# A change to a kernel

A Trainium2 kernel in raw Bass. Each change is traced through the code before it is run; then its result is given, and at the end why.

## The inputs

From the reference program:

~~~python
D_MODEL = 1024
BATCH = 1
SEQ = 256
DEPTH = 1
DEC_BATCH = 8
DEC_SEQ = 8
PAST_LEN = 2048
PAGE_SIZE = 128
MIX_WIDTH = D_MODEL
RET_WIDTH = MIX_WIDTH // 2
RET_HEADS = 4
RET_HEAD_DIM = RET_WIDTH // RET_HEADS
MLSTM_WIDTH = MIX_WIDTH - RET_WIDTH
MLSTM_HEADS = 4
MLSTM_HEAD_DIM = MLSTM_WIDTH // MLSTM_HEADS
CONV_WIDTH = 4
CHUNK = 128
ROPE_BASE = 10000.0
N_EXPERTS = 32
TOP_K = 4
D_FF = D_MODEL
SWIGLU_LIMIT = 7.0
SWIGLU_ALPHA = 1.702
EXPERT_BLOCK = 128
N_MOD = 6
EPS = 1e-6
PROJ_SIZES = (RET_WIDTH, RET_WIDTH, RET_WIDTH, RET_WIDTH, 2 * MLSTM_WIDTH, MLSTM_WIDTH, MLSTM_WIDTH, MLSTM_HEADS, MLSTM_HEADS)
PROJ_COLS = sum(PROJ_SIZES)
kernel_name = 'hybrid_retention_mlstm_moe_step'
_drawn_inputs = setup_inputs
def setup_inputs(seed: int = 0) -> dict:
    key = jax.random.key(seed)
    ks = iter(jax.random.split(key, 32))
    f32 = jnp.float32
    def nrm(shape, scale):
        return jax.random.normal(next(ks), shape, f32) * scale
    return {
        'x_prompt': nrm((BATCH, SEQ, D_MODEL), 1.0),
        'x_sample': nrm((DEC_BATCH, DEC_SEQ, D_MODEL), 1.0),
        'c_prompt': nrm((BATCH, D_MODEL), 1.0),
        'c_sample': nrm((DEC_BATCH, D_MODEL), 1.0),
        'state_ret': nrm((DEPTH, DEC_BATCH, RET_HEADS, RET_HEAD_DIM, RET_HEAD_DIM), 0.5),
        'state_mlstm_c': nrm((DEPTH, DEC_BATCH, MLSTM_HEADS, MLSTM_HEAD_DIM, MLSTM_HEAD_DIM), 0.5),
        'state_mlstm_n': nrm((DEPTH, DEC_BATCH, MLSTM_HEADS, MLSTM_HEAD_DIM), 0.5),
        'state_mlstm_m': nrm((DEPTH, DEC_BATCH, MLSTM_HEADS), 1.0),
        'state_conv': nrm((DEPTH, DEC_BATCH, CONV_WIDTH - 1, 2 * MLSTM_WIDTH), 1.0),
        'w_mod': nrm((DEPTH, D_MODEL, N_MOD * D_MODEL), 0.5 * D_MODEL ** -0.5),
        'b_mod': nrm((DEPTH, N_MOD * D_MODEL), 0.02),
        'g_mix': 1.0 + nrm((DEPTH, D_MODEL), 0.02),
        'g_ffn': 1.0 + nrm((DEPTH, D_MODEL), 0.02),
        'w_in': nrm((DEPTH, D_MODEL, PROJ_COLS), D_MODEL ** -0.5),
        'b_igate': nrm((DEPTH, MLSTM_HEADS), 0.1),
        'b_fgate': jnp.linspace(3.0, 6.0, MLSTM_HEADS, dtype=f32)[None, :] + nrm((DEPTH, MLSTM_HEADS), 0.1),
        'w_conv': nrm((DEPTH, CONV_WIDTH, 2 * MLSTM_WIDTH), CONV_WIDTH ** -0.5),
        'b_conv': nrm((DEPTH, 2 * MLSTM_WIDTH), 0.02),
        'g_ret': 1.0 + nrm((DEPTH, RET_HEADS, RET_HEAD_DIM), 0.02),
        'g_mlstm': 1.0 + nrm((DEPTH, MLSTM_HEADS, MLSTM_HEAD_DIM), 0.02),
        'w_out': nrm((DEPTH, MIX_WIDTH, D_MODEL), MIX_WIDTH ** -0.5),
        'w_router': nrm((DEPTH, D_MODEL, N_EXPERTS), D_MODEL ** -0.5),
        'b_router': nrm((DEPTH, N_EXPERTS), 0.01),
        'w_up': nrm((DEPTH, N_EXPERTS, D_MODEL, 2 * D_FF), D_MODEL ** -0.5),
        'b_up': nrm((DEPTH, N_EXPERTS, 2 * D_FF), 0.02),
        'w_down': nrm((DEPTH, N_EXPERTS, D_FF, D_MODEL), D_FF ** -0.5),
        'b_down': nrm((DEPTH, N_EXPERTS, D_MODEL), 0.02),
        'g_final': 1.0 + nrm((D_MODEL,), 0.02),
    }
def setup_inputs(seed=0):
    import zlib
    import numpy as np
    out = dict(_drawn_inputs(seed))
    spreads = {}
    factors = {'g_ffn': 3.414,
     'g_ret': 7.69,
     'g_mlstm': 8.0,
     'b_router': 5.831,
     'b_up': 8.0,
     'b_down': 33.583,
     'g_final': 9.349}
    for name, (base, spread) in spreads.items():
        noise = np.random.default_rng([zlib.crc32(name.encode()), seed]).standard_normal(out[name].shape)
        drawn = base * np.exp(spread * noise) if base else spread * noise
        out[name] = __import__('jax').numpy.asarray(drawn.astype(out[name].dtype))
    for name, factor in factors.items():
        out[name] = (out[name] * factor).astype(out[name].dtype)
    return out
~~~

## The kernel

This version passes the check below. Parts that the changes do not touch are left out, as marked.

~~~python
import numpy as np
import concourse.bass as bass
from concourse import mybir
from contextlib import ExitStack
D = 1024
KD = D // 128
SEQ, NSEQ, TS = 256, 8, 8
NTOK = SEQ + NSEQ * TS
NT = 3
ROWS = [128, 128, 64]
H = 4
HD = 128
NE = 32
# ... lines 14 to 17 left out
BIG_BLOCK = 128
SIZES = (32, 64, 96, 128)
ROUNDS = -(-NTOK // BIG_BLOCK)
SLOT = 4096
def log_gamma():
    return np.log1p(-np.exp2(-5.0 - np.arange(H, dtype=np.float32))).astype(np.float32)
def constant_tables():
# ... lines 25 to 53 left out
    t["slots"] = np.tile(np.arange(1, ROUNDS * 128 + 1, dtype=f), (128, 1))
# ... lines 55 to 57 left out
def gate_selectors():
    s = np.zeros((128, 4, NTOK), np.float32)
    cond = np.concatenate([np.zeros(SEQ, int), 1 + np.arange(NSEQ * TS) // TS])
    for t in range(4):
        s[32 * t + cond, t, np.arange(NTOK)] = 1
    return s.reshape(128, 4 * NTOK)
def build(nc, a):
    F32, BF, I32, U32 = mybir.dt.float32, mybir.dt.bfloat16, mybir.dt.int32, mybir.dt.uint32
    ALU, ACT, AX = mybir.AluOpType, mybir.ActivationFunctionType, mybir.AxisListType
    X = AX.X
# ... lines 68 to 70 left out
    with ctx:
        WORDS = 53200
        mem = ctx.enter_context(nc.sbuf_tensor("mem", [128, WORDS], F32))
        psum = ctx.enter_context(nc.psum_tensor("psum", [128, 8, 512], F32))
        def at(off, *shape):
            n = int(np.prod(shape))
            assert off + n <= WORDS, (off, shape)
            v = mem[:, off:off + n]
            if len(shape) == 1:
                return v
            names = "abcd"[:len(shape)]
            return v.rearrange(f"p ({' '.join(names)}) -> p {' '.join(names)}",
                               **{k: s for k, s in zip(names, shape)})
        def at_bf(off, *shape):
            n = int(np.prod(shape))
            v = mem[:, off:off + n // 2].bitcast(BF)
# ... lines 87 to 93 left out
        cursor = [6 * SLOT]
        def take(n):
            o = cursor[0]
            cursor[0] += n
            assert cursor[0] <= WORDS, cursor[0]
            return o
        const_off = {}
        C0 = cursor[0]
        for k, v in tabs.items():
            const_off[k] = take(v.shape[1])
        CW = cursor[0] - C0
# ... lines 105 to 109 left out
        cT_off = take(KD * 32)
        cT = at(cT_off, KD, 32)
        P = at_bf(cT_off, NT, 128); bsel = at_bf(cT_off + 192, 128)
        parT = at(take(KD * 32), KD, 32)
        coefA_off = take(KD * 9)
        coefA = at(coefA_off, KD, 9)
        tri_bf = at_bf(coefA_off, 128)
        coefF = at(take(KD * 9), KD, 9)
        stat = at(take(160), 160)
        gt = {k: at(take(NT * H), NT, H) for k in
              ("ipre", "fpre", "fabs", "b", "g", "M", "mt", "mprev", "wint", "expm", "wk", "btot", "mlast")}
        igf = at(take(16), 16)
        m0all = at(take(32), NSEQ, H)
        m0tok = at(take(4), 4)
        cdec = at(take(64), 2, 32)
        nT = at(take(64), 2, 32)
        wg_off = take(KD * 8)
        wg = at(wg_off, KD, 8)
        ones_bf = at_bf(wg_off, 128)
        wr = at(take(KD * NE), KD, NE)
        selS = at(take(4 * 64), 4, 64)
        pos = at(take(NT * 33), NT, 33)
# ... lines 132 to 140 stand in the diff
        idx8 = mem[:, cursor[0]:cursor[0] + 24].bitcast(U32).rearrange("p (t k) -> p t k", t=NT)
        take(24)
        idxf = at(take(24), NT, 8)
        nmax = at(take(4), 4)
        logit = at(take(96), NT, 32)
        pexp = at(take(96), NT, 32)
        ss = at(take(12), 12)
        halves = at(take(4), 4)
        rs = at(take(8), 8)
        B0 = cursor[0]
        o = B0
        hT = at(o, KD, NTOK)
        comb = at(o + 1532, H, HD + 1)
        nrm = at(o + 2048, H, 128)
        xg = at(o, KD, 128)
        Pg = at(o + 1024, NT, 128); G = at(o + 1408, NTOK)
        o += KD * NTOK
        modr = at(o, 12, 128)
        yd = at(o, 2, 512)
        gateA_p = at(o, D); gateA_s = at(o + D, 512)
        o += 1536
        modT = at(o, 48, 9); o += 432
        rk = at(o, NT, 512); rv = at(o + 1536, NT, 512); yfin = at(o, NT, D); prow = at(o + 1536, D)
        acc = yfin; o += 3072
        mo = at(o, NT, 512); rg = at(o + 1536, NT, 512); xin = at(o, NT, D)
        h2p = at_bf(o, 3, NT, D); o += 3072
        rq = at(o, NT, 512); crow = at(o, D); o += 1536
        gateF_p = at(o, D); gateF_s = at(o + D, D)
        gnorm = at(o + 2 * D, 512)
# ... lines 170 to 172 left out
        qkT = at(o, KD, NTOK); o += KD * NTOK
        rT = at(o, KD, NTOK); xnT = rT; o += KD * NTOK
        x2 = at(o5, NT, D)
        lgT = at(o5 + 6144, NTOK)
# ... lines 177 to 179 left out
        actT = at(o5 + 6144, KD, 128); bparts = at_bf(o5 + 7168, 3 * D)
# ... lines 181 to 190 left out
        vmask0 = at(o, NSEQ, HD); convrow = at(o, D); lgTm = at(o, NTOK); o += 1024
# ... lines 192 to 210 left out
        def S(name):
            if name not in sems:
                sems[name] = ctx.enter_context(nc.semaphore(name))
            return sems[name]
        loaded = [S(f"slot{c}_loaded") for c in range(6)]
        used = [S(f"slot{c}_used") for c in range(6)]
        UP, DOWN = 8, 4
        PIECES = UP + DOWN
# ... lines 219 to 222 left out
        def by_size(eng, count, f):
            if count is None:
                f(SIZES[3])
                return
            with eng.If(count <= SIZES[1]):
                with eng.If(count <= SIZES[0]):
                    f(SIZES[0])
                with eng.Else():
                    f(SIZES[1])
                eng.nop()
            with eng.Else():
                with eng.If(count <= SIZES[2]):
                    f(SIZES[2])
                with eng.Else():
                    f(SIZES[3])
                eng.nop()
        def flat(bank0, n):
            return psum[:, bank0:bank0 + -(-n // 512), :].rearrange("p b n -> p (b n)")[:, 0:n]
        def rows_of(t):
            return flat(2 if t < 2 else 6, D)
        def chained(eng, name):
            n = [0]
            def step(ins):
                n[0] += 1
                ins.then_inc(S(name), 1)
                eng.wait_ge(S(name), n[0])
# ... lines 249 to 289 left out
        def _(sp):
            sp.dma_start(crow[0:1, :], a["c_prompt"]).then_inc(S("c_in"), 16)
            sp.dma_start(crow[1:9, :], a["c_sample"]).then_inc(S("c_in"), 16)
            sp.dma_start(ident, a["tables"][:, 0:128]).then_inc(S("tables_in"), 16)
            for n in range(3):
                sp.dma_start(slot8(n), chunk_source(CH[n])).then_inc(loaded[n], 16)
            sp.dma_start(xin[:, 0:2, :], a["x_prompt"][0].rearrange("(t p) d -> p t d", p=128)).then_inc(S("x_in"), 16)
            sp.dma_start(xin[0:64, 2, :], a["x_sample"].rearrange("b t d -> (b t) d")).then_inc(S("x_in"), 16)
            for n in range(3, NCH):
                if n == 6:
                    sp.dma_start(at(C0 + 128, CW - 128), a["tables"][:, 128:CW]).then_inc(S("more_tables_in"), 16)
                    selectors = a["selectors"].rearrange("p (u t) -> p u t", u=4)
                    sp.dma_start(selP, selectors[:, :, 0:128]).then_inc(S("sel_in"), 16)
                    sp.dma_start(selS, selectors[:, :, SEQ:NTOK]).then_inc(S("sel_in"), 16)
                if n >= 4:
                    sp.wait_ge(used[n % 4], n // 4)
                sp.dma_start(slot8(n % 4), chunk_source(CH[n])).then_inc(loaded[n % 4], 16)
            def load_state(i):
                src = a["state_mlstm_c"] if i >= H else a["state_ret"]
                sp.dma_start(S0(i)[:, :, 0:HD], src[0][:, i % H].rearrange("b d e -> d b e"))\
                    .then_inc(S(f"S0_in{i}"), 16)
            for c in (2, 3):
                sp.wait_ge(used[c], USES[c])
            for i in range(2, 2 * H):
                load_state(i)
            sp.wait_ge(S("mod_biased"), 12)
            sp.wait_ge(S("projected"), Q["gateA_s"] + 1)
            load_state(0)
            load_state(1)
            def expert_piece(e, c):
                if c < UP:
                    src = a["w_up"][0][e, 128 * c:128 * c + 128, :]
                    dst = piece_slot(c, 2 * D)
                else:
                    src = a["w_down"][0][e, 256 * (c - UP):256 * (c - UP) + 256, :].rearrange("(p h) n -> p h n", h=2)
                    dst = piece_slot(c, 2, D)
                sp.dma_start(dst, src).then_inc(piece_in[c], 16)
            for i in range(2 * H):
                sp.wait_ge(S("carriedS"), i + 1)
                dst = a["c_s"] if i >= H else a["ret_s"]
                sp.dma_start(dst[0][:, i % H].rearrange("b d e -> d b e"), S0(i)[:, :, 0:HD]).then_inc(S("S0_out"), 16)
            sp.wait_ge(S("S0_out"), 16 * 2 * H)
            for c in (2, 3, 4, 5, 0, 1):
                if c < 4:
                    sp.wait_ge(used[c], USES[c])
                elif c == 5:
                    sp.wait_ge(S("y_ready"), len(GROUPS))
                    sp.wait_ge(S("state_out"), 16 * STORES)
                expert_piece(0, 2 * c)
                expert_piece(0, 2 * c + 1)
            with sp.Fori(1, NE) as e:
                for c in range(PIECES):
# ... lines 342 to 348 stand in the diff
                        for c in range(PIECES):
                            sp.wait_ge(piece_done[c], r * NE + e)
                            expert_piece(e, c)
            with sp.Else():
                sp.nop()
            sp.wait_ge(S("y_out"), 16 * 2)
            sp.wait_ge(S("state_out"), 16 * STORES)
        @block.tensor
        def _(pe):
            def bank_free(q):
                if q >= BANKS:
                    pe.wait_ge(S("evacuated"), q - BANKS + 1)
            def take_chunk(n):
                pe.wait_ge(loaded[n % 4], 16 * (n // 4 + 1))
                return slot8(n % 4)
            pe.wait_ge(S("tables_in"), 16)
# ... lines 365 to 453 left out
            for n in range(4, 20):
# ... lines 455 to 461 left out
                if name.startswith("mqk"):
                    for m in range(4):
                        q = Q[f"{name}_{m}"]
                        bank_free(q)
                        for k in range(KD):
                            last = pe.matmul(psum[:, q % BANKS, 0:NTOK], w[:, k, 128 * m:128 * m + 128], hT[:, k, :],
# ... lines 468 to 495 left out
                if name == "mqk1":
# ... lines 497 to 499 left out
                    for k in range(KD):
                        last = pe.matmul(psum[0:8, q % BANKS, 0:NTOK], wg[:, k, :], hT[:, k, :],
# ... lines 502 to 529 left out
                if name == "rv":
                    for h in range(2 * H):
                        src = (rq, rk)[h // H]
# ... lines 533 to 535 left out
                        for t in range(NT):
                            last = pe.transpose(psum[:, q % BANKS, tok(t)],
                                                src[0:ROWS[t], t, 128 * (h % H):128 * (h % H) + 128],
# ... lines 539 to 544 left out
            def scores(g):
                kind, t = GROUPS[g]
                n = ROWS[t]
                src = qkT if kind else rT
                if g >= 2:
                    pe.wait_ge(S("sT_ready"), g - 1)
                for h in range(H):
                    last = pe.matmul(psum[0:n, score_bank(g), n * h:n * h + n], src[:, H + h, tok(t)],
                                     src[:, h, tok(t)], start=True, stop=True)
                last.then_inc(S("scored"), 1)
            scores(0)
            for g, (kind, t) in enumerate(GROUPS):
                n = ROWS[t]
                w = HD + kind
                src = qkT if kind else rT
# ... lines 560 to 571 left out
                if t < 2:
                    if t == 1:
                        pe.wait_ge(S("carried"), kind + 1)
                        for h in range(H):
                            last = pe.matmul(psum[0:n, 3 + h // 2, 129 * (h % 2):129 * (h % 2) + w],
                                             src[:, h, tok(t)], Cst[:, kind, h, 0:w], start=True, stop=True)
# ... lines 578 to 643 left out
            def turn_normed(t):
# ... lines 645 to 648 left out
                for k in range(KD):
                    last = pe.transpose(flat(0, D)[:, 128 * k:128 * k + n], yfin[0:n, t, 128 * k:128 * k + 128],
# ... lines 651 to 733 left out
            def gather(i, count):
# ... lines 735 to 740 left out
                                                 h2p[:, part, t, 128 * k:128 * k + 128], P[:, t, 0:slots],
                                                 start=(part == 0 and t == 0), stop=(part == 2 and t == NT - 1))
                    last.then_inc(S("gathered"), 1)
                if count is None:
                    products(128)
                    return
                with pe.If(count <= 64):
                    products(64)
                with pe.Else():
                    products(128)
            def up_products(slots, weights):
                if slots in (32, 96):
                    w = weights.rearrange("p (l n) -> p l n", l=2)
                    return [(psum[32 * q:32 * q + 32, g, :], slice(32 * g, 32 * g + 32), w[:, :, 256 * q:256 * q + 256])
                            for g in range(slots // 32) for q in range(4)]
                if slots == 64:
                    return [(psum[64 * q:64 * q + 64, lin, :], slice(0, 64),
# ... lines 758 to 769 stand in the diff
                last.then_inc(S("up_done"), 1)
            def turn_activations(it, slots):
                pe.wait_ge(S("act_ready"), it + 1)
                for j in range(KD * slots // 128):
                    last = pe.transpose(flat(0, D)[:, 128 * j:128 * j + 128],
                                        gt_.rearrange("p u (w i h) -> p u w h i", w=2, h=2)[:, j // 4, j // 2 % 2, j % 2, :],
                                        ident)
                last.then_inc(S("act_turned"), 1)
            def down(it, slots):
                tiles = 1 if slots == 96 else 128 // slots
                pieces = KD // tiles
                for u in range(2):
                    pe.matmul(psum[0:slots, 6 + u, :], bsel[:, 0:slots],
                              bparts[:, 2 * D + 512 * u:2 * D + 512 * u + 512], start=True, stop=False)
                pe.wait_ge(S("actT_ready"), it + 1)
                last = [None] * DOWN
                for j in range(pieces):
                    for u in range(2):
                        for q in range(tiles):
                            piece = q * pieces + j
                            c = piece // 2
                            if slots == 96:
                                turned = actT.rearrange("p j s -> p (j s)")[:, 0:8 * slots] \
                                    .rearrange("p (j s) -> p j s", j=KD)[:, piece, :]
                            else:
                                turned = actT[:, j, slots * q:slots * q + slots]
                            if last[c] is None:
                                pe.wait_ge(piece_in[UP + c], 16 * (it + 1))
                            last[c] = pe.matmul(psum[slots * q:slots * q + slots, 6 + u, :], turned,
                                                piece_slot(UP + c, 2, D)[:, piece % 2, 512 * u:512 * u + 512],
                                                start=(j == 0 and q > 0), stop=(j == pieces - 1))
                for c in range(DOWN):
# ... lines 802 to 839 stand in the diff
            with pe.Fori(0, NE) as e:
# ... lines 841 to 855 stand in the diff
                             (prow[5:6, :], a["g_mix"]), (prow[6:7, :], a["g_ffn"]),
                             (prow[7:31, :], a["state_conv"][0].rearrange("b j n -> (b j) n"))):
                act.dma_start(dst, src).then_inc(S("params_in"), 16)
            act.dma_start(nrow[0:32, :], a["state_mlstm_n"][0].rearrange("b h d -> (b h) d")).then_inc(S("nstate_in"), 16)
            act.wait_ge(S("c_in"), 32)
            act.activation(crow[0:9, :], crow[0:9, :], ACT.Silu).then_inc(S("c_silu"), 1)
            def bank(q, n=128):
                return psum[0:n, q % BANKS, :]
            def evac(name, pairs):
                act.wait_ge(S("projected"), Q[name] + 1)
                for dst, src in pairs[:-1]:
                    act.copy(dst, src)
                act.copy(*pairs[-1]).then_inc(S("evacuated"), 1)
            def bq(name):
                return Q[name] % BANKS
            act.wait_ge(S("zeroed"), 1)
            evac("c", [(cT[:, :, 0:9], psum[:, 0, 0:256].rearrange("p (k c) -> p k c", k=KD)[:, :, 0:9])])
            for t in range(4):
                src = a["b_mod"][0].rearrange("(n t j) -> t n j", t=4, j=128)[t]
                act.dma_start(bmod[32 * t:32 * t + 32, :, :], src.partition_broadcast(32)).then_inc(S("bmod_in"), 16)
# ... lines 876 to 885 left out
            def evac_modT(n):
                src = psum[:, bq(f"modT{n}"), 0:128].rearrange("p (t c) -> p t c", t=4)[:, :, 0:9]
                evac(f"modT{n}", [(modT[:, 4 * n:4 * n + 4, :], src)])
# ... lines 889 to 891 left out
            junk = at(o5, D)
# ... lines 893 to 903 left out
            for k in range(KD):
                evac(f"xnT{k}", [(xnT[:, k, :], psum[:, bq(f"xnT{k}"), 0:NTOK])])
# ... lines 906 to 919 left out
            for n in range(4, 20):
# ... lines 921 to 923 left out
                elif name.startswith("mqk"):
                    for m in range(4):
                        k = 4 * int(name[3:]) + m
                        p = psum[:, bq(f"{name}_{m}"), :]
                        evac(f"{name}_{m}", [(xpp[:, k, 3:], p[:, 0:SEQ]),
                                             (xps[:, k, :, 3:], p[:, SEQ:NTOK].rearrange("p (b t) -> p b t", b=NSEQ))])
                else:
                    for t in range(NT):
# ... lines 932 to 938 left out
                        if t < 2:
                            src = psum[:, b, :]
                            if name == "mv":
                                src = src.rearrange("p (h e) -> p h e", h=4)
                            evac(f"{name}_{t}", [(dst(128, 0, 512), src)])
                        else:
                            pairs = []
                            for u in range(2):
                                src = psum[64 * u:64 * u + 64, b, 0:256]
                                if name == "mv":
                                    src = src.rearrange("p (h e) -> p h e", h=2)
                                pairs.append((dst(64, 256 * u, 256 * u + 256), src))
                            evac(f"{name}_{t}", pairs)
                if name == "mqk1":
                    evac("gates", [(lgTm[0:8, :], psum[0:8, bq("gates"), 0:NTOK])])
# ... lines 954 to 968 left out
                if name == "rv":
                    for h in range(2 * H):
                        evac(f"rT{h}", [(rT[:, h, :], psum[:, bq(f"rT{h}"), 0:NTOK])])
                    decays(0)
                if name == "mo":
                    for m in (6, 7, 8, 9):
                        evac_modT(m)
                    for u in range(2):
                        evac(f"gateF_p{u}", [(gateF_p[:, 512 * u:512 * u + 512], bank(Q[f"gateF_p{u}"]))])
# ... lines 978 to 1015 left out
            for k in range(KD):
                act.wait_ge(S("proj2"), k + 1)
                act.copy(hT[:, k, :], psum[:, k % 6, 0:NTOK]).then_inc(S("evac2"), 1)
# ... lines 1019 to 1027 left out
            def take_part(t, part):
                n = ROWS[t]
                if part == 0:
                    act.wait_ge(S("h2_rows"), t + 1)
                    src = rows_of(t)[0:n]
                else:
                    act.wait_ge(S(f"rest{part - 1}"), t + 1)
                    src = yfin[0:n, t, :]
                act.copy(h2p[0:n, part, t, :], src).then_inc(S(f"part{part}"), 1)
# ... lines 1037 to 1056 left out
            def copy_gathered(i, count):
                def copy(slots):
                    act.wait_ge(S("gathered"), i + 1)
                    act.copy(xg[:, :, 0:slots], flat(4, D).rearrange("p (k s) -> p k s", k=KD)[:, :, 0:slots])\
                       .then_inc(S("xg_ready"), 1)
                if count is None:
                    copy(128)
                    return
                with act.If(count <= 64):
# ... lines 1066 to 1068 left out
            def expert(r, e, it, count, count_next):
                ig = r * (NE + 1) + e
                def sigmoid(slots):
                    n = 8 * slots
                    act.wait_ge(S("gate_ready"), it + 1)
                    act.activation(sg.rearrange("p u n -> p (u n)")[:, 0:n], gt_.rearrange("p u n -> p (u n)")[:, 0:n],
                                   ACT.Sigmoid, scale=1.702).then_inc(S("sig_ready"), 1)
                def turned(slots):
                    n = 8 * slots
                    act.wait_ge(S("act_turned"), it + 1)
                    if slots == 96:
                        by_piece = actT.rearrange("p j s -> p (j s)")[:, 0:n] \
                            .rearrange("p (q h g s) -> p h g q s", q=4, h=2, g=3)
                        by_turn = flat(0, n).rearrange("p (g h q s) -> p h g q s", g=3, h=2, q=4)
# ... lines 1083 to 1085 left out
                    act.copy(actT.rearrange("p j s -> p (j s)")[:, 0:n], flat(0, n)).then_inc(S("actT_ready"), 1)
                by_size(act, count, sigmoid)
                copy_gathered(ig + 1, count_next)
                by_size(act, count, turned)
                act.wait_ge(S("Pg_turned"), it + 1)
                act.wait_ge(S("scattered"), 3 * it + 3)
                act.copy(G, psum[:, 2, 0:NTOK]).then_inc(S("G_ready"), 1)
                for c in range(UP, PIECES):
                    act.wait_ge(piece_done[c], it + 1)
                act.copy(yd.rearrange("p u n -> p (u n)"), flat(6, D)).then_inc(S("y_copied"), 1)
            act.wait_ge(S("P_zero"), 1)
            act.wait_ge(S("yd_zero"), 1)
            act.nop().then_inc(S("G_ready"), 1)
            act.nop().then_inc(S("y_copied"), 1)
            copy_gathered(0, None)
            act.wait_ge(S("counts_ready"), 1)
            with act.Fori(0, NE) as e:
# ... lines 1103 to 1109 stand in the diff
                    with act.Fori(0, NE) as e:
                        expert(r, e, r * NE + e, None, None)
            with act.Else():
                act.nop()
            act.dma_start(gfin.rearrange("p u n -> p (u n)"), a["g_final"].partition_broadcast(128)).then_inc(S("gfin_in"), 16)
            for t in range(NT):
                act.wait_ge(S("x3_ready"), t + 1)
                act.wait_ge(S("squares"), 9 + t)
                act.activation(gt_.rearrange("p u n -> p (u n)")[0:ROWS[t], :], x2[0:ROWS[t], t, :], ACT.Square,
                               accum_out=ss[0:ROWS[t], t:t + 1]).then_inc(S("squares"), 1)
            act.wait_ge(S("y_final"), 2)
            act.dma_start(a["y_prompt"][0].rearrange("(t p) d -> p t d", p=128), x2[:, 0:2, :]).then_inc(S("y_out"), 16)
            act.wait_ge(S("y_final"), 3)
            act.dma_start(a["y_sample"].rearrange("b t d -> (b t) d"), x2[0:64, 2, :]).then_inc(S("y_out"), 16)
            act.wait_ge(S("y_out"), 32)
            act.wait_ge(S("state_out"), 16 * STORES)
            act.wait_ge(S("conv_out"), 32)
        @block.gpsimd
        def _(pool):
# ... lines 1129 to 1140 left out
            def rstd(out, src, scale):
                step(pool.tensor_scalar(out, src, scale, EPS, ALU.mult, ALU.add))
                return pool.tensor_tensor(out, out, halves[0:out.shape[0], 0:out.shape[1]], ALU.pow)
            def mod_bias(n):
                pool.wait_ge(S("evacuated"), Q[f"mod{n}"] + 1)
                pool.tensor_tensor(modr[:, n, :], modr[:, n, :], bmod[:, n, :], ALU.add).then_inc(S("mod_biased"), 1)
# ... lines 1147 to 1150 left out
            rstd(rs[:, 0:3], ss[:, 0:3], 1.0 / D).then_inc(S("rstd_ready"), 1)
# ... lines 1152 to 1184 left out
            def mask_queries(i):
                q = (qkT if i >= H else rT)[:, i % H, SEQ:NTOK].rearrange("p (b t) -> p b t", b=NSEQ)
# ... lines 1187 to 1236 left out
            def row_rstd(t):
# ... lines 1238 to 1240 left out
                step(pool.tensor_scalar(r, ss[0:n, 3 + 2 * t:4 + 2 * t], ss[0:n, 4 + 2 * t:5 + 2 * t], 1.0 / D,
                                        ALU.add, ALU.mult))
                step(pool.tensor_scalar(r, r, EPS, None, ALU.add))
                pool.tensor_tensor(r, r, halves[0:n, 0:1], ALU.pow).then_inc(S("rstd_ready"), 1)
                pool.wait_ge(S("rstd_ready"), 2 + t)
            for t in range(NT):
                row_rstd(t)
            pool.wait_ge(S("h2_rows"), NT)
            pool.memset(G, 0.0)
            pool.wait_ge(S("residual"), 6)
            pool.memset(yd, 0.0).then_inc(S("yd_zero"), 1)
            def expert(r, e, it):
                pool.wait_ge(piece_done[UP], it + 1)
                pick_bias(e + 1)
            def pick_bias(e):
                col = bass.ds(e, 1) if not isinstance(e, int) else slice(e, e + 1)
                pool.tensor_copy(bsel, K("biasrow")[:, col].to_broadcast([128, 128])).then_inc(S("bsel_ready"), 1)
            pool.wait_ge(S("bparts_in"), 16 * 12)
            pick_bias(0)
# ... lines 1260 to 1266 stand in the diff
                        expert(r, e, r * NE + e)
            with pool.Else():
                pool.nop()
            for t in range(NT):
                pool.wait_ge(S("squares"), 10 + t)
                n = ROWS[t]
                rstd(rs[0:n, t:t + 1], ss[0:n, t:t + 1], 1.0 / D).then_inc(S("rstd3"), 1)
        @block.vector
        def _(dve):
            step = chained(dve, "dve_step")
            TT, TSC, STT = dve.tensor_tensor, dve.tensor_scalar, dve.scalar_tensor_tensor
            dve.wait_ge(S("rstd_ready"), 1)
            for t in range(NT):
                TSC(xin[0:ROWS[t], t, :], xin[0:ROWS[t], t, :], rs[0:ROWS[t], t:t + 1], None, ALU.mult)\
                    .then_inc(S("xn_ready"), 1)
            def modulate(src, coef, n0, g_row, sem):
                step(STT(coef, modT[:, n0 + 8:n0 + 16, :], 1.0,
                         parT[:, :, g_row:g_row + 1].to_broadcast([128, KD, 9]), ALU.add, ALU.mult))
                for k in range(KD):
                    TSC(hT[:, k, 0:SEQ], src[:, k, 0:SEQ], coef[:, k, 0:1], modT[:, n0 + k, 0:1], ALU.mult, ALU.add)
                def seqs(v):
                    return v[:, :, SEQ:NTOK].rearrange("p k (b t) -> p k b t", b=NSEQ)
                def cols(v):
                    return v.unsqueeze(3).to_broadcast([128, KD, NSEQ, TS])
                step(TT(seqs(hT), seqs(src), cols(coef[:, :, 1:9]), ALU.mult))
                TT(seqs(hT), seqs(hT), cols(modT[:, n0:n0 + 8, 1:9]), ALU.add).then_inc(S(sem), 1)
# ... lines 1293 to 1296 left out
            for j in range(4):
                for k in range(KD):
                    wj = parT[:, k, j:j + 1]
                    outs = (qkT[:, k, 0:SEQ], qkT[:, k, SEQ:NTOK].rearrange("p (b t) -> p b t", b=NSEQ))
                    ins = (xpp[:, k, j:j + SEQ], xps[:, k, :, j:j + TS])
                    for y, x in zip(outs, ins):
                        if j == 0:
                            last = TSC(y, x, wj, parT[:, k, 4:5], ALU.mult, ALU.add)
                        else:
                            last = STT(y, x, wj, y, ALU.mult, ALU.add)
# ... lines 1307 to 1313 left out
            for m, (name, z) in enumerate((("rq", rq), ("rk", rk))):
                for t in range(NT):
# ... lines 1316 to 1325 left out
                    last = TT(v[:, :, 1, :], ta[0:n, :, 1, :], tb[0:n, :, 1, :], ALU.add)
# ... lines 1327 to 1332 left out
            TT(gt["ipre"], gtok[:, :, 0:4], igf[:, 0:4].unsqueeze(1).to_broadcast([128, NT, H]), ALU.add)
            step(TT(gt["fpre"], gtok[:, :, 4:8], igf[:, 4:8].unsqueeze(1).to_broadcast([128, NT, H]), ALU.add))
            STT(gt["fabs"], gt["fpre"], -1.0, gt["fpre"], ALU.mult, ALU.max).then_inc(S("fabs_ready"), 1)
            dve.wait_ge(S("fexp"), 1)
            TSC(gt["fabs"], gt["fabs"], 1.0, None, ALU.add).then_inc(S("fabs_ready"), 1)
# ... lines 1338 to 1348 left out
            for t in range(NT):
# ... lines 1350 to 1352 left out
                if t == 1:
                    TT(gt["mprev"][:, 1, :], gt["mlast"][:, 0, :], gt["btot"][:, 0, :], ALU.add)
# ... lines 1355 to 1360 left out
                step(TT(tbv, psum[0:n, 6, 0:H * n].rearrange("p (h j) -> p h j", h=H),
                        mask[0:n, 0:n].unsqueeze(1).to_broadcast([n, H, n]), ALU.add))
                step(dve.reduce_max(M_[0:n, t, :], tbv, X))
                step(TT(M_[0:n, t, :], M_[0:n, t, :], gt["mprev"][0:n, t, :], ALU.max))
                TT(gt["mt"][0:n, t, :], b_[0:n, t, :], M_[0:n, t, :], ALU.add)
# ... lines 1366 to 1405 left out
            step(dve.reduce_sum(gt["wk"][0:64, 2, :], Wm[0:64, 2, :, TS - 1:64:TS], X))
# ... lines 1407 to 1413 left out
            def carry(g):
# ... lines 1415 to 1417 left out
                def carry_prompt():
# ... lines 1419 to 1424 left out
                    for h in range(H):
                        dec = float(np.exp(lg[h] * np.float32(128))) if kind == 0 else cdec[:, 0, h:h + 1]
                        last = STT(Cst[:, kind, h, 0:w], Cst[:, kind, h, 0:w], dec,
                                   psum[:, 5 + h // 2, 129 * (h % 2):129 * (h % 2) + w], ALU.mult, ALU.add)
                    last.then_inc(S("carried"), 1)
                def carry_samples():
                    for h in range(H):
# ... lines 1432 to 1435 left out
                        if kind == 0:
                            dec = float(np.exp(lg[h] * np.float32(TS)))
                            last = STT(s0, s0, dec, ps, ALU.mult, ALU.add)
                        else:
                            for b in range(NSEQ):
                                STT(s0[:, b, :], s0[:, b, :], cdec[:, 1, H * b + h:H * b + h + 1], ps[:, b, :],
                                    ALU.mult, ALU.add)
# ... lines 1443 to 1445 left out
                            last = TT(nh(1), nh(1), psum[:, 0, NSEQ * h:NSEQ * h + NSEQ], ALU.add)
                        last.then_inc(S("carriedS"), 1)
                carry_prompt() if t < 2 else carry_samples()
            def combine(g):
# ... lines 1450 to 1456 left out
                else:
# ... lines 1458 to 1461 left out
                    TT(cv, cv, pair_view(1, n, w), ALU.add).then_inc(S("combined"), 1)
# ... lines 1463 to 1511 left out
            step(STT(coefF, modT[:, 32:40, :], 1.0, parT[:, :, 6:7].to_broadcast([128, KD, 9]), ALU.add, ALU.mult))
            step(dve.memset(pos, 0.0))
            dve.wait_ge(S("x2_in"), 32)
            def residual(t, u):
# ... lines 1516 to 1526 left out
                TT(xs, xs, gated, ALU.add).then_inc(S("residual"), 1)
# ... lines 1528 to 1531 left out
            def modulate_tile(t):
                dve.wait_ge(S("xn2_turned"), t + 1)
                src = flat(0, D).rearrange("p (k s) -> p k s", k=KD)
                if t < 2:
                    for k in range(KD):
                        last = TSC(hT[:, k, tok(t)], src[:, k, :], coefF[:, k, 0:1], modT[:, 24 + k, 0:1],
                                   ALU.mult, ALU.add)
# ... lines 1539 to 1544 left out
                dst = seqs(hT[:, :, SEQ:NTOK])
                step(TT(dst, seqs(src[:, :, 0:64]), cols(coefF[:, :, 1:9]), ALU.mult))
                TT(dst, dst, cols(modT[:, 24:32, 1:9]), ALU.add).then_inc(S("h2_ready"), 1)
# ... lines 1548 to 1555 left out
            def choose(t):
                n = ROWS[t]
                dve.wait_ge(S("logits"), t + 1)
                TT(logit[0:n, t, :], psum[0:n, 5, 32 * t:32 * t + 32], brout[0:n, :], ALU.add)\
# ... lines 1560 to 1570 left out
                for k in range(4):
                    if k == 0:
                        last = TSC(route[0:n, t, :], K("eidx")[0:n, :], idxf[0:n, t, 0:1], None, ALU.is_equal)
                    else:
                        last = STT(route[0:n, t, :], K("eidx")[0:n, :], idxf[0:n, t, k:k + 1], route[0:n, t, :],
                                   ALU.is_equal, ALU.add)
# ... lines 1577 to 1615 left out
            def expert(r, e, it, count):
                ig = r * (NE + 1) + e
                one_hot(r, e + 1, ig + 1)
# ... lines 1619 to 1626 left out
                    last.then_inc(S("Pg_ready"), 1)
                def swiglu(slots):
                    n = 8 * slots
                    g_, s_, l_ = (v.rearrange("p u n -> p (u n)")[:, 0:n] for v in (gt_, sg, li))
                    gate_in = flat(0, n)
                    lin_in = psum[:, 0, 256:512] if slots == 32 else flat(slots // 64, n)
                    if slots == 96:
                        g_, s_, l_ = (v.rearrange("p (g n) -> p g n", g=3) for v in (g_, s_, l_))
                        gate_in = psum[:, 0:3, 0:256]
                        lin_in = psum[:, 0:3, 256:512]
                    dve.wait_ge(S("up_done"), it + 1)
                    TSC(g_, gate_in, 7.0, None, ALU.min).then_inc(S("gate_ready"), 1)
                    TSC(l_, lin_in, 7.0, -7.0, ALU.min, ALU.max).then_inc(S("lin_clipped"), 1)
                    dve.wait_ge(S("lin_clipped"), it + 1)
                    dve.wait_ge(S("gate_ready"), it + 1)
                    STT(l_, l_, 1.0, g_, ALU.add, ALU.mult).then_inc(S("lin_gated"), 1)
                    dve.wait_ge(S("lin_gated"), it + 1)
# ... lines 1644 to 1658 stand in the diff
                for t in range(NT):
                    n = ROWS[t]
                    gate = gateF_p if t < 2 else gateF_s[0:64]
                    finish_step(TT(acc[0:n, t, :], acc[0:n, t, :], gate, ALU.mult))
                    finish_step(TT(x2[0:n, t, :], x2[0:n, t, :], acc[0:n, t, :], ALU.add))
                for t in range(NT):
# ... lines 1665 to 1671 stand in the diff
                            cols = slice(512 * u, 512 * u + 512)
                            last = TT(acc[0:64, 2, cols], psum[64 * u:64 * u + 64, 3, :], gateF_s[0:64, cols], ALU.mult)
                        finish_step(last)
                    TT(x2[0:n, t, :], x2[0:n, t, :], acc[0:n, t, :], ALU.add).then_inc(S("x3_ready"), 1)
            one_hot(0, 0, 0)
            leave_rest(2, 0)
# ... lines 1678 to 1684 stand in the diff
                n = ROWS[t]
                step(TT(pexp[0:n, t, :], pexp[0:n, t, :], route[0:n, t, :], ALU.mult))
                step(dve.reduce_sum(nmax[0:n, t:t + 1], pexp[0:n, t, :], X))
                step(dve.reciprocal(nmax[0:n, t:t + 1], nmax[0:n, t:t + 1]))
                step(TSC(gate[0:n, t, 0:NE], pexp[0:n, t, :], nmax[0:n, t:t + 1], None, ALU.mult))
            for part in range(3):
                dve.wait_ge(S(f"part{part}"), NT)
            dve.memset(acc, 0.0).then_inc(S("added"), 1)
            dve.wait_ge(S("added"), 1)
# ... lines 1694 to 1700 stand in the diff
                    with dve.Fori(0, NE) as e:
                        expert(r, e, r * NE + e, None)
                finish(NE * ROUNDS)
            with dve.Else():
                finish(NE)
            dve.wait_ge(S("gfin_in"), 16)
            for t in range(NT):
                n = ROWS[t]
                dve.wait_ge(S("rstd3"), t + 1)
                STT(x2[0:n, t, :], x2[0:n, t, :], rs[0:n, t:t + 1], gfin.rearrange("p u n -> p (u n)")[0:n, :],
                    ALU.mult, ALU.mult).then_inc(S("y_final"), 1)
_OUTS = [("y_prompt", (1, SEQ, D)), ("y_sample", (NSEQ, TS, D)),
         ("ret_p", (1, 1, H, HD, HD)), ("c_p", (1, 1, H, HD, HD)), ("n_p", (1, 1, H, HD)), ("m_p", (1, 1, H)),
         ("conv_p", (1, 1, 3, D)),
         ("ret_s", (1, NSEQ, H, HD, HD)), ("c_s", (1, NSEQ, H, HD, HD)), ("n_s", (1, NSEQ, H, HD)),
         ("m_s", (1, NSEQ, H)), ("conv_s", (1, NSEQ, 3, D))]
def kernel(**inputs):
# ... lines 1718 to 1736 left out
~~~

## The check

Each version is built for the chip and then run in the instruction-level simulator with its race detector on. The run must end, and the outputs must be finite and agree with the reference within bounds. A version can fail by a data race, a semaphore race, a deadlock, NaN or inf, wrong values, a read of memory that it has not written, or a refusal by the build. The simulator fills memory that was never written with NaN and refuses most reads of bytes that still belong to an earlier tile.

## Change 1, to the kernel above

~~~diff
--- before.py
+++ after.py
@@ -132,9 +132,9 @@
         gate = at(take(NT * 33), NT, 33)
         route = at_bf(take(NT * NE // 2), NT, NE)
         brout = at(take(NE), NE)
-        counts = at(take(33), 33)
-        counts_i = mem[:, cursor[0]:cursor[0] + 33].bitcast(I32)
-        take(33)
+        counts = at(take(NE + 2), NE + 2)
+        counts_i = mem[:, cursor[0]:cursor[0] + NE + 2].bitcast(I32)
+        take(NE + 2)
         hr = at(take(4), 4)
         mv2 = at(take(8), H, 2)
         top8 = at(take(24), NT, 8)
@@ -342,7 +342,7 @@
                     sp.wait_ge(piece_done[c], e)
                     expert_piece(e, c)
             sp.wait_ge(S("counts_ready"), 1)
-            most = sp.value_load(counts_i[0:1, NE:NE + 1], min_val=0, max_val=NTOK)
+            most = sp.value_load(counts_i[0:1, NE + 1:NE + 2], min_val=0, max_val=NTOK)
             with sp.If(most > BIG_BLOCK):
                 with sp.Fori(1, ROUNDS) as r:
                     with sp.Fori(0, NE) as e:
@@ -758,12 +758,15 @@
                              weights[:, D * lin + 512 * q:D * lin + 512 * q + 512])
                             for lin in range(2) for q in range(2)]
                 return [(psum[:, b, :], slice(0, 128), weights[:, 512 * b:512 * b + 512]) for b in range(4)]
-            def up(it, slots):
-                for c in range(UP):
+            AHEAD = 2
+            def up(it, slots, pieces):
+                for c in pieces:
                     pe.wait_ge(piece_in[c], 16 * (it + 1))
                     for out, cols, moving in up_products(slots, piece_slot(c, 2 * D)):
                         last = pe.matmul(out, xg[:, c, cols], moving, start=(c == 0), stop=False)
                     last.then_inc(piece_done[c], 1)
+                if pieces[-1] < UP - 1:
+                    return
                 pe.wait_ge(S("bsel_ready"), it + 1)
                 for out, cols, moving in up_products(slots, bparts[:, 0:2 * D]):
                     last = pe.matmul(out, bsel[:, cols], moving, start=False, stop=True)
@@ -802,38 +805,36 @@
                     last[c].then_inc(piece_done[UP + c], 1)
             def scatter(it, t):
                 for u in range(2):
-                    out = psum[:, 2 + 2 * t + u, :] if t < 2 else psum[64 * u:64 * u + 64, 3, :]
+                    out = psum[:, 4 + 2 * t + u, :] if t < 2 else psum[64 * u:64 * u + 64, 3, :]
                     last = pe.matmul(out, G[:, tok(t)], yd[:, u, :], start=True, stop=True)
                 last.then_inc(S("scattered"), 1)
             def expert(r, e, it, count, count_next):
                 ig = r * (NE + 1) + e
                 pe.wait_ge(S("xg_ready"), ig + 1)
+                pe.wait_ge(S("added"), 3 * it + 1)
+                by_size(pe, count, lambda slots: up(it, slots, range(AHEAD)))
                 pe.wait_ge(S("G_ready"), it + 1)
-                pe.wait_ge(S("added"), 3 * it + 1)
-                by_size(pe, count, lambda slots: up(it, slots))
+                pe.wait_ge(S("y_copied"), it + 1)
+                scatter(it, 0)
+                scatter(it, 1)
+                by_size(pe, count, lambda slots: up(it, slots, range(AHEAD, UP)))
+                pe.wait_ge(S("added"), 3 * it + 2)
                 gather(ig + 1, count_next)
-                pe.wait_ge(S("y_copied"), it + 1)
-                pe.wait_ge(S("gate_ready"), it + 1)
-                pe.wait_ge(S("lin_clipped"), it + 1)
-                scatter(it, 0)
-                pe.wait_ge(S("xg_ready"), ig + 2)
-                scatter(it, 1)
                 by_size(pe, count, lambda slots: turn_activations(it, slots))
                 pe.wait_ge(S("Pg_ready"), it + 1)
-                pe.wait_ge(S("added"), 3 * it + 2)
                 for t in range(NT):
                     n = ROWS[t]
                     last = pe.transpose(psum[:, 2, tok(t)], Pg[0:n, t, :], ident[0:n, 0:n])
                 last.then_inc(S("Pg_turned"), 1)
                 scatter(it, 2)
+                pe.wait_ge(S("added"), 3 * it + 3)
                 by_size(pe, count, lambda slots: down(it, slots))
-            def last_scatter(its):
+            def last_scatter(its, gathers):
+                pe.wait_ge(S("xg_ready"), gathers)
                 pe.wait_ge(S("G_ready"), its + 1)
                 pe.wait_ge(S("y_copied"), its + 1)
                 pe.wait_ge(S("added"), 3 * its + 1)
                 for t in range(NT):
-                    if t == 2:
-                        pe.wait_ge(S("added"), 3 * its + 2)
                     scatter(its, t)
             gather_first()
             pe.wait_ge(S("counts_ready"), 1)
@@ -841,15 +842,16 @@
                 count = pe.value_load(counts_i[0:1, bass.ds(e, 1)], min_val=0, max_val=NTOK)
                 count_next = pe.value_load(counts_i[0:1, bass.ds(e + 1, 1)], min_val=0, max_val=NTOK)
                 expert(0, e, e, count, count_next)
-            most = pe.value_load(counts_i[0:1, NE:NE + 1], min_val=0, max_val=NTOK)
+            most = pe.value_load(counts_i[0:1, NE + 1:NE + 2], min_val=0, max_val=NTOK)
             with pe.If(most > BIG_BLOCK):
                 with pe.Fori(1, ROUNDS) as r:
+                    pe.wait_ge(S("xg_ready"), r * (NE + 1))
                     gather(r * (NE + 1), None)
                     with pe.Fori(0, NE) as e:
                         expert(r, e, r * NE + e, None, None)
-                last_scatter(NE * ROUNDS)
+                last_scatter(NE * ROUNDS, (NE + 1) * ROUNDS)
             with pe.Else():
-                last_scatter(NE)
+                last_scatter(NE, NE + 1)
         @block.scalar
         def _(act):
             for dst, src in ((prow[0:4, :], a["w_conv"][0]), (prow[4:5, :], a["b_conv"]),
@@ -1103,7 +1105,7 @@
                 count = act.value_load(counts_i[0:1, bass.ds(e, 1)], min_val=0, max_val=NTOK)
                 count_next = act.value_load(counts_i[0:1, bass.ds(e + 1, 1)], min_val=0, max_val=NTOK)
                 expert(0, e, e, count, count_next)
-            most = act.value_load(counts_i[0:1, NE:NE + 1], min_val=0, max_val=NTOK)
+            most = act.value_load(counts_i[0:1, NE + 1:NE + 2], min_val=0, max_val=NTOK)
             with act.If(most > BIG_BLOCK):
                 with act.Fori(1, ROUNDS) as r:
                     copy_gathered(r * (NE + 1), None)
@@ -1260,7 +1262,7 @@
             with pool.Fori(0, NE) as e:
                 expert(0, e, e)
             pool.wait_ge(S("counts_ready"), 1)
-            most = pool.value_load(counts_i[0:1, NE:NE + 1], min_val=0, max_val=NTOK)
+            most = pool.value_load(counts_i[0:1, NE + 1:NE + 2], min_val=0, max_val=NTOK)
             with pool.If(most > BIG_BLOCK):
                 with pool.Fori(1, ROUNDS) as r:
                     with pool.Fori(0, NE) as e:
@@ -1644,15 +1646,16 @@
                     dve.wait_ge(S("sig_ready"), it + 1)
                     TT(g_, l_, s_, ALU.mult).then_inc(S("act_ready"), 1)
                 by_size(dve, count, lambda slots: weighted(128 if slots == 96 else slots))
+                add_scattered(it, 0)
+                add_scattered(it, 1)
                 by_size(dve, count, swiglu)
-                add_scattered(it)
-            def add_scattered(it):
-                for t in range(NT):
-                    dve.wait_ge(S("scattered"), 3 * it + t + 1)
-                    v = acc[:, t, :] if t < 2 else acc[:, 2, 0:512]
-                    src = flat((2, 4, 3)[t], D if t < 2 else 512)
-                    TT(v, v, src, ALU.add).then_inc(S("added"), 1)
+                add_scattered(it, 2)
                 dve.wait_ge(S("added"), 3 * it + 4)
+            def add_scattered(it, t):
+                dve.wait_ge(S("scattered"), 3 * it + t + 1)
+                v = acc[:, t, :] if t < 2 else acc[:, 2, 0:512]
+                src = flat((4, 6, 3)[t], D if t < 2 else 512)
+                TT(v, v, src, ALU.add).then_inc(S("added"), 1)
             def finish(its):
                 finish_step = chained(dve, "finish_step")
                 finish_step(dve.tensor_copy(acc[0:64, 2, 512:D], acc[64:128, 2, 0:512]))
@@ -1665,7 +1668,7 @@
                     n = ROWS[t]
                     dve.wait_ge(S("scattered"), 3 * its + t + 1)
                     if t < 2:
-                        TT(acc[:, t, :], flat(2 + 2 * t, D), gateF_p, ALU.mult).then_inc(S("added"), 1)
+                        TT(acc[:, t, :], flat(4 + 2 * t, D), gateF_p, ALU.mult).then_inc(S("added"), 1)
                         dve.wait_ge(S("added"), 3 * its + 2 + t)
                     else:
                         for u in range(2):
@@ -1678,7 +1681,8 @@
             leave_rest(1, 1)
             leave_rest(2, 1)
             step(dve.tensor_copy(counts[:, 0:NE], psum[:, 0, 0:32]))
-            step(dve.reduce_max(counts[:, NE:NE + 1], counts[:, 0:NE], X))
+            dve.memset(counts[:, NE:NE + 1], 0.0)
+            step(dve.reduce_max(counts[:, NE + 1:NE + 2], counts[:, 0:NE], X))
             dve.tensor_copy(counts_i, counts).then_inc(S("counts_ready"), 1)
             dve.wait_ge(S("softmax_exp"), 1)
             for t in range(NT):
@@ -1694,7 +1698,7 @@
             with dve.Fori(0, NE) as e:
                 count = dve.value_load(counts_i[0:1, bass.ds(e, 1)], min_val=0, max_val=NTOK)
                 expert(0, e, e, count)
-            most = dve.value_load(counts_i[0:1, NE:NE + 1], min_val=0, max_val=NTOK)
+            most = dve.value_load(counts_i[0:1, NE + 1:NE + 2], min_val=0, max_val=NTOK)
             with dve.If(most > BIG_BLOCK):
                 with dve.Fori(1, ROUNDS) as r:
                     one_hot(r, 0, r * (NE + 1))
~~~

### Trace

1. Hunks in order.
- `counts` and `counts_i` grow from 33 to `NE + 2` = 34 words each.
- SP, PE, ACT, Pool and DVE now load `most` from column 33 rather than 32.
- `up` takes a range of pieces, and `AHEAD = 2`.
- `scatter` moves t=0 and t=1 from banks 2-3 and 4-5 to banks 4-5 and 6-7. t=2 stays in bank 3.
- PE `expert` is reordered: two pieces of `up`, then waits on `G_ready` and `y_copied`, scatters 0 and 1, the rest of `up`, the gather, the turn, the `Pg` transposes, scatter 2, `down`. The waits on `gate_ready`, `lin_clipped` and `xg_ready >= ig + 2` go.
- `last_scatter` gains an `xg_ready` wait and drops an `added` wait. The round loop gains an `xg_ready` wait.
- DVE `add_scattered` is split by t. Parts 0 and 1 run before `swiglu`, and `finish` reads the new banks.
- A `memset` of `counts` column 32 is added.

2. Counts. Does each column have a writer before it is read? Columns 0..31 come from the `tensor_copy`, column 32 from the `memset`, column 33 from `reduce_max` over `counts[:, 0:NE]`. The cast `dve.tensor_copy(counts_i, counts)` covers all 34 columns and raises `counts_ready`. The memset carries no increment, but it sits ahead of the stepped `reduce_max` on the same engine's strict FIFO, and the wait on that later instruction stands before the cast. At e=31, `count_next` reads column 32 and is now 0 instead of the maximum. PE `gather` and ACT `copy_gathered` both take the 64-slot branch from that same value, so they agree. The two regions grow by 8 bytes each.

3. `added` values. The acc memset makes it 1. Iteration `it` raises it to 3it+2, 3it+3 and 3it+4 for t=0, 1, 2. For it=0, `up` waits 1, the gather waits 2, and `down` waits 3. For it=5 these are 16, 17 and 18; for it=31 they are 94, 95 and 96. Banks 4-5 are scattered only after `xg_ready >= ig+1` (the gather's copy is out) and gathered into only after DVE's add 0. Banks 6-7 are scattered after `y_copied >= it+1`, and `down` writes them after DVE's add 1. Both pairs close.

4. Can the new order deadlock? DVE now waits for scatters 0 and 1 before `swiglu`. PE reaches them after two pieces and after `G_ready` and `y_copied` of the previous iteration, none of which needs this iteration's `swiglu`. The gather then needs add 0, which DVE makes before `swiglu`. `down` needs add 1, also earlier. ACT's order of sigmoid, gathered copy, turned copy, G, yd matches PE's order of up, gather, turn, Pg, scatter 2, down. No cycle appears in the printed lines.

5. Do the removed waits on `gate_ready` and `lin_clipped` matter? Their banks 0-3 are next rewritten by `turn_activations`, the Pg transposes and scatter 2. All follow `pe.wait_ge(S("act_ready"), it + 1)`, which DVE raises after both clips and the multiply. Closed.

6. Does splitting `up` disturb accumulation? `start=(c == 0)` occurs only in the first call. Scatters 0 and 1 clear written-bits in banks 4-7 only, while `up` uses banks 0-3; the Trainium skill's PSUM page limits a clear to the output's bank and quadrants. The early return, `1 < 7`, omits the bias in the first call, and the second call ends at 7 and adds it. Closed.

7. Is every bank of 0-3 free when the first two pieces start?
- At 96 and 128 slots banks 0-1 were last read by ACT's turned copy, and after a 64-slot expert bank 1 by DVE's clip; `down` waited on `actT_ready` in the previous iteration, which follows both.
- Bank 3 was last read by add 2; `added >= 3it+1` covers it.
- Bank 2 last held the Pg transposes, `pe.transpose(psum[:, 2, tok(t)], ...)`. Its reader is ACT's `act.copy(G, psum[:, 2, 0:NTOK]).then_inc(S("G_ready"), 1)`. The matching wait, `pe.wait_ge(S("G_ready"), it + 1)`, stood before all of `up`; it now stands after `up(it, slots, range(AHEAD))`.

8. Which sizes write bank 2 there? At 128 slots, `psum[:, b, :]` for b in 0..3 includes it. At 96, `psum[32 * q:32 * q + 32, g, :]` for g in 0..2 includes it. At 32 only bank 0 is written, and at 64 only banks 0-1. So a count above 64 in any expert e >= 1 is needed. The mean is 320*4/32 = 40 tokens, but prompt tokens share one modulation and the mixer outputs, with gains near 8, share recurrent state. Uneven routing with a maximum above 64 over 31 experts is very likely.

9. Does another path order the G copy of it=0 before the first pieces of it=1? Take PE's waits in turn.
- `xg_ready >= 2` comes from `copy_gathered(1)`, ahead of the G copy on ACT.
- `added >= 4` comes from DVE's add 2, which waits only for `scattered >= 3`. ACT's G copy also waits for `scattered >= 3`, so the two are siblings. Whatever the omitted DVE lines wait for precedes scatter 2 or concerns earlier events.
- `actT_ready >= 1` in `down` precedes the G copy on ACT.
- `piece_in[0]` and `piece_in[1]` follow SP's waits on `piece_done` from PE, long before.
- `added >= 3` in `down` follows scatter 1.
None follows the G copy. `y_copied >= 2` would, but it too is waited for only after the first pieces.

10. So PE's write of bank 2 and ACT's read of it are unordered. `down` usually lies between them in time, yet that is duration, not a semaphore. The PSUM page asks for a guard by bank and quadrant between two engines and says the hardware does not arbitrate. No printed line shows a barrier at the `Fori` back edge.

11. Remaining places. `last_scatter` waits `xg_ready` 33 in the ordinary case, which is the number of gathers 0..32, so banks 4-5 are free. `y_copied` frees banks 6-7 and `added >= 3*its+1` frees bank 3. `finish` reads `flat(4 + 2 * t, D)`, matching `scatter`. The round loop waits `xg_ready >= 33r` before gathering into banks 4-5.

12. The forecast is a data race on PSUM bank 2, between ACT's copy into G and the next expert's first two `up` pieces, at the first expert after expert 0 with more than 64 tokens. The only escape is that no such expert has more than 64 tokens. Every other place closed.

Verdict before the run: it fails with a data race (chance of passing: 11 in 100).

### Result

The version failed with a data race.

~~~text
PsumBankConflict: PSUM bank conflict (core 0): PE WRITE(psum) and the earlier Activation READ(psum) both use PSUM bank 2, partitions 0-31, and nothing orders them: the earlier instruction is Activation instruction #202 and engine PE is only synchronized with Activation instructions through #201.
Prior Instruction I-3237 : ACT TensorCopy wait:S[scattered]>=R[Activation_tmp_3234] out=[dt.float32@mem_set+30827:[[53200, 128], [1, 320]]] in=[dt.float32@psum_set+1024:[[4096, 128], [1, 320]]]  update:S[G_ready]++1
Current Instruction I-1905 :  PE Matmult out=[dt.float32@psum_set+1024:[[4096, 32], [1, 512]]] in=[dt.float32@mem_set:[[53200, 128], [1024, 2], [1, 256]], dt.float32@mem_set+29483:[[53200, 128], [1, 32]]] start_tensor_calc=True stop_tensor_calc=False tile_size=(128, 32) tile_position=(0, 0) 
~~~

## Trying a fix

Steps 7 to 10 found this fault. PE's Matmult at `psum_set+1024`, bank 2, has two blocks of 256 columns, the 96-slot form with g = 2, in an early `up` piece. ACT's unordered read is #202, `act.copy(G, ...)`; PE knows ACT through #201. The `G_ready` wait must precede those pieces.

~~~diff
--- before.py
+++ after.py
@@ -812,7 +812,7 @@
                 ig = r * (NE + 1) + e
                 pe.wait_ge(S("xg_ready"), ig + 1)
+                pe.wait_ge(S("G_ready"), it + 1)
                 pe.wait_ge(S("added"), 3 * it + 1)
                 by_size(pe, count, lambda slots: up(it, slots, range(AHEAD)))
-                pe.wait_ge(S("G_ready"), it + 1)
                 pe.wait_ge(S("y_copied"), it + 1)
                 scatter(it, 0)
~~~

For it >= 1, `G_ready >= it + 1` includes the previous expert's G copy, so bank 2 is free before the early pieces; for it = 0 the nop supplies it. ACT raises it after `Pg_turned` and scatter 2, both earlier on PE, so no cycle arises. The early pieces still precede the `y_copied` wait and scatters 0 and 1. The remaining risk is a hidden conflict in a left-out wait for P or Pg, which the stop may have masked. Chance of passing: 90 in 100.

The patched version passed the check.

The run confirms that the new place of the `G_ready` wait ends the race, with no hidden conflict in the simulator; the patched version was not run on a chip. The patch cures the fault and gives up the overlap of the early pieces with the G copy. At 32 and 64 slots that order is not needed: a wait inside the 96 and 128 forms, before `c == 0`, would also do, if every form still waits for `G_ready` before scatter 0, which reads G.

## Why change 1 failed

The rule is the Trainium skill's PSUM page: guard by bank and quadrant, since the hardware does not arbitrate and overlap raises `PSUM_COLLISION`. Before the change, the wait on `G_ready` stood above all of `up`, so no piece could start before the previous copy into G was done. Whether `down` always outlasts the copy on a chip is not run.

The trace in hindsight. Steps 7 and 9 decided it. Step 2 says the regions "grow by 8 bytes each"; each grows from 33 to 34 words, 4 bytes, 8 in all. Step 8 says a count above 64 "in any expert e >= 1 is needed", and step 12 repeats it as "The only escape"; expert 0 alone above 128 suffices, because the later rounds pass `None` and run 128 slots. Step 9's sentence on the omitted DVE lines was a guess, and step 8's routing estimate was one too; the message settles both, with a 96-slot expert and PE synchronized only through #201.

To carry over. When part of a matmul group is moved ahead of a wait, list every PSUM bank and quadrant that part writes for each size branch, and check that a remaining wait covers the last earlier access to each by any other engine.
